# A change to a kernel

A Trainium2 kernel in Tile. Each change is traced through the code before it is run; then its result is given, and at the end why.

## The inputs

From the reference program:

~~~python
D_MODEL = 1024
BATCH = 1
SEQ = 1024
DEPTH = 2
HEAD_DIM = 64
N_A_LAYERS = DEPTH // 2
N_B_LAYERS = DEPTH - N_A_LAYERS
MAIN_W = (3 * D_MODEL) // 4
DIFF_HEADS = MAIN_W // (2 * HEAD_DIM)
DIFF_W = DIFF_HEADS * 2 * HEAD_DIM
SB_HEADS = MAIN_W // HEAD_DIM
SB_W = SB_HEADS * HEAD_DIM
MEM_HEADS = 4
MEM_LEN = 256
MEM_W = D_MODEL - MAIN_W
MEM_HEAD_DIM = MEM_W // MEM_HEADS
MIX_W = DIFF_W + MEM_W
A_IN = 3 * DIFF_W + MEM_W + MIX_W
B_IN = SB_W + MEM_W + MIX_W
ROPE_DIM = HEAD_DIM // 4
ROPE_THETA = 500000.0
BLOCK = 128
EPS = 1e-6
kernel_name = "yoco_diffattn_stickbreak_memory_hybrid"
_drawn_inputs = setup_inputs
def setup_inputs(seed: int = 0) -> dict:
    key = jax.random.key(seed)
    ks = jax.random.split(key, 24)
    nrm = lambda k, shape: jax.random.normal(k, shape, jnp.float32)
    gain = lambda k, shape: 1.0 + 0.02 * nrm(k, shape)
    s_in = D_MODEL ** -0.5
    return {
        "x": nrm(ks[0], (BATCH, SEQ, D_MODEL)),
        "mem": nrm(ks[1], (BATCH, MEM_LEN, D_MODEL)),
        "positions": jnp.broadcast_to(jnp.arange(SEQ, dtype=jnp.int32), (BATCH, SEQ)),
        "a_norm": gain(ks[2], (N_A_LAYERS, D_MODEL)),
        "a_w_in": nrm(ks[3], (N_A_LAYERS, D_MODEL, A_IN)) * s_in,
        "a_q_norm": gain(ks[4], (N_A_LAYERS, HEAD_DIM)),
        "a_k_norm": gain(ks[5], (N_A_LAYERS, HEAD_DIM)),
        "a_lambda_q1": 0.1 * nrm(ks[6], (N_A_LAYERS, HEAD_DIM)),
        "a_lambda_k1": 0.1 * nrm(ks[7], (N_A_LAYERS, HEAD_DIM)),
        "a_lambda_q2": 0.1 * nrm(ks[8], (N_A_LAYERS, HEAD_DIM)),
        "a_lambda_k2": 0.1 * nrm(ks[9], (N_A_LAYERS, HEAD_DIM)),
        "a_subln": gain(ks[10], (N_A_LAYERS, 2 * HEAD_DIM)),
        "a_w_out": nrm(ks[11], (N_A_LAYERS, MIX_W, D_MODEL)) * (MIX_W ** -0.5),
        "kv_norm": gain(ks[12], (D_MODEL,)),
        "w_kv_shared": nrm(ks[13], (D_MODEL, 2 * SB_W)) * s_in,
        "b_norm": gain(ks[14], (N_B_LAYERS, D_MODEL)),
        "b_w_in": nrm(ks[15], (N_B_LAYERS, D_MODEL, B_IN)) * s_in,
        "b_w_out": nrm(ks[16], (N_B_LAYERS, MIX_W, D_MODEL)) * (MIX_W ** -0.5),
        "mem_norm": gain(ks[17], (DEPTH, D_MODEL)),
        "mem_w_kv": nrm(ks[18], (DEPTH, D_MODEL, 2 * MEM_W)) * s_in,
        "mem_q_norm": gain(ks[19], (DEPTH, MEM_HEAD_DIM)),
        "mem_k_norm": gain(ks[20], (DEPTH, MEM_HEAD_DIM)),
    }
def setup_inputs(seed=0):
    import zlib
    import numpy as np
    out = dict(_drawn_inputs(seed))
    spreads = {}
    factors = {'a_norm': 3.328,
     'a_q_norm': 7.348,
     'a_k_norm': 6.316,
     'a_lambda_q1': 5.236,
     'a_lambda_k2': 8.0,
     'a_subln': 6.139,
     'kv_norm': 8.0,
     'b_norm': 8.0,
     'mem_norm': 8.0,
     'mem_q_norm': 8.0,
     'mem_k_norm': 8.0}
    for name, (base, spread) in spreads.items():
        noise = np.random.default_rng([zlib.crc32(name.encode()), seed]).standard_normal(out[name].shape)
        drawn = base * np.exp(spread * noise) if base else spread * noise
        out[name] = __import__('jax').numpy.asarray(drawn.astype(out[name].dtype))
    for name, factor in factors.items():
        out[name] = (out[name] * factor).astype(out[name].dtype)
    return out
~~~

## The kernel

This version passes the check below. Parts that the changes do not touch are left out, as marked.

~~~python
from contextlib import ExitStack
import concourse.bass as bass
import concourse.tile as tile
from concourse import mybir
from concourse._compat import with_exitstack
from concourse.masks import make_identity
F32 = mybir.dt.float32
F32R = mybir.dt.float32r
BF16 = mybir.dt.bfloat16
AF = mybir.ActivationFunctionType
ALU = mybir.AluOpType
AX = mybir.AxisListType
# ... lines 13 to 17 left out
NH = 6
TWO_PI = 6.283185307179586476925286766559
GA, GKV, GB, GM, GS = 0, 8, 16, 24, 40
def _parts(value, bits, n):
    import math
    out = []
    for _ in range(n):
        m, e = math.frexp(value)
        q = math.ldexp(math.floor(m * 2 ** bits), e - bits)
        out.append(q)
        value -= q
        if value <= 0.0:
            break
    return out
@with_exitstack
def trunk(ctx: ExitStack, tc: tile.TileContext, xT, memT, pos, gains, vecs, wA, wAm, wAg, wAo,
          wB, wBm, wBg, wBo, wM, invf, out):
    nc = tc.nc
    P = 128
    V, S, G, T = nc.vector, nc.scalar, nc.gpsimd, nc.tensor
# ... lines 38 to 44 stand in the diff
    ep = ctx.enter_context(tc.tile_pool(name="ep", bufs=4))
    wtp = ctx.enter_context(tc.tile_pool(name="wtp", bufs=2))
    wk = ctx.enter_context(tc.tile_pool(name="wk", bufs=2))
    sm = ctx.enter_context(tc.tile_pool(name="sm", bufs=4))
    slp = ctx.enter_context(tc.tile_pool(name="slp", bufs=4))
    drp = ctx.enter_context(tc.tile_pool(name="drp", bufs=1, space=bass.MemoryType.DRAM))
    psc = ctx.enter_context(tc.tile_pool(name="psc", bufs=3, space=PSUM))
    ppj = ctx.enter_context(tc.tile_pool(name="ppj", bufs=2, space=PSUM))
    ptr = ctx.enter_context(tc.tile_pool(name="ptr", bufs=3, space=PSUM))
    y_dr = [drp.tile([2, 8, P, 512], F32, name=f"y_dr{l}") for l in range(2)]
    x1_dr = drp.tile([2, P, 8, 512], F32, name="x1_dr")
    identF = cst.tile([P, P], F32, name="identF")
    make_identity(nc, identF)
    identR = cst.tile([P, P], F32R, name="identR")
    V.tensor_copy(identR, identF)
    identB = cst.tile([P, P], BF16, name="identB")
    V.tensor_copy(identB, identF)
    maskA = cst.tile([P, P], BF16, name="maskA")
    G.memset(maskA, 0.0)
    G.affine_select(out=maskA, in_=maskA, pattern=[[-1, P]], compare_op=ALU.is_ge, fill=NEG,
                    base=0, channel_multiplier=1)
    maskS = cst.tile([P, P], BF16, name="maskS")
    G.memset(maskS, 0.0)
    G.affine_select(out=maskS, in_=maskS, pattern=[[-1, P]], compare_op=ALU.is_gt, fill=NEG,
                    base=0, channel_multiplier=1)
    onesD = cst.tile([P, 1], F32, name="onesD")
    V.memset(onesD, 1.0 / 1024.0)
    onesV = cst.tile([P, 1], F32, name="onesV")
    V.memset(onesV, 1.0 / 128.0)
    mhalf = cst.tile([P, 8], F32, name="mhalf")
    V.memset(mhalf, -0.5)
# ... lines 76 to 86 stand in the diff
        return tc.high_priority(offset=off)
# ... lines 88 to 122 stand in the diff
    rb = cst.tile([P, 1024], F32, name="rb")
    def squares(a, x, first):
        if first:
            S.activation(a[:, 0, :], x, AF.Square)
# ... lines 127 to 133 stand in the diff
                hs[c] = hp.tile([P, 2, 8, 512], F32R, name="h", tag="h")
# ... lines 135 to 144 stand in the diff
                else:
                    g = gn[:, gbase + kt:gbase + kt + 1]
                    S.activation(h[:, 0, kt, :], xs[:, j, :], AF.Copy, scale=g)
                    V.scalar_tensor_tensor(h[:, 1, kt, :], xs[:, j, :], g, h[:, 0, kt, :].bitcast(F32),
                                           ALU.mult, ALU.subtract)
                if l == 0:
                    squares(st["a"], xs[:, j, :], kt == 0)
        r = r_t[l][:, 4 * c:4 * c + 4]
        def norms():
            ms = ptr.tile([P, 512], F32, name="ms", tag="tr")
            for b in range(4):
                T.matmul(ms[:, b:b + 1], st["a"][:, 0, b * P:(b + 1) * P], onesD, start=True, stop=True)
            V.tensor_scalar(r, ms[:, :4], EPS, None, ALU.add)
            rsqrt_pool(r, 4)
            for g in range(4):
                V.tensor_scalar(rq_t[l][:, 4 * c:4 * c + 4, g], r, 0.125 if g < 2 else 1.0, None, ALU.mult)
        def rows():
            t = ptr.tile([P, 512], F32, name="rows", tag="tr")
            for b in range(4):
# ... lines 164 to 178 stand in the diff
        big = TWO_PI * 4096.0
        V.tensor_scalar(m, ang, 1.0 / big, MAGIC, ALU.mult, ALU.add)
        V.tensor_scalar(m, m, MAGIC, None, ALU.subtract)
        for c in _parts(big, 7, 8):
            V.scalar_tensor_tensor(ang, m, -c, ang, ALU.mult, ALU.add)
        V.tensor_scalar(n, ang, 1.0 / TWO_PI, MAGIC, ALU.mult, ALU.add)
        V.tensor_scalar(n, n, MAGIC, None, ALU.subtract)
        for c in _parts(TWO_PI, 11, 4):
            V.scalar_tensor_tensor(ang, n, -c, ang, ALU.mult, ALU.add)
# ... lines 188 to 191 left out
        V.memset(hpi, TWO_PI / 4.0)
        S.activation(sn, ang, AF.Sin)
        S.activation(cs, ra, AF.Sin, scale=-1.0, bias=hpi)
        sn3 = sn.rearrange("p (b f) -> p b f", f=8)
        cs3 = cs.rearrange("p (b f) -> p b f", f=8)
        nsn = tab[:, 9, :]
        V.tensor_scalar(nsn, sn, -1.0, None, ALU.mult)
# ... lines 199 to 205 stand in the diff
                tt(V, cg[:, :, qk, sl], cs3, gv[:, sl].unsqueeze(1).broadcast_to([P, 8, 8]), ALU.mult)
                tt(V, sg[:, :, qk, sl], nsn3 if half == 0 else sn3,
                   gv[:, so].unsqueeze(1).broadcast_to([P, 8, 8]), ALU.mult)
# ... lines 209 to 215 stand in the diff
            tt(V, t[:, i, :], lv[:, 2 * i, :], lv[:, 2 * i + 1, :], ALU.mult)
        V.tensor_reduce(d, t, AX.X, ALU.add)
        S.activation(d, d, AF.Exp)
# ... lines 219 to 225 stand in the diff
        ss = sm.tile([P, 4], F32, name="ss", tag="ss")
        V.tensor_reduce(ss[:, :ng], sq[:, :ng * 64].rearrange("p (g d) -> p g d", d=64), AX.X, ALU.add)
        with urgent():
            G.tensor_scalar(ss[:, :ng], ss[:, :ng], 1.0 / 64.0, EPS, ALU.mult, ALU.add)
            rsqrt_pool(ss[:, :ng], ng)
            G.tensor_tensor(ss[:, :ng], ss[:, :ng], rq, ALU.mult)
        return ss
    def split_qk(A4, scale=None):
        nat = new_nat()
        kd = A4[:, 1, :, :].unsqueeze(2).broadcast_to([P, 2, 2, 64])
        kh = nat[:, 4:8, :].rearrange("p (c e) d -> p c e d", c=2)
        if scale is None:
            S.copy(nat[:, 0:4:3, :], A4[:, 0, :, :])
            S.copy(kh, kd)
        else:
            S.activation(nat[:, 0:4:3, :], A4[:, 0, :, :], AF.Copy, scale=scale)
            S.activation(kh, kd, AF.Copy, scale=scale)
        for i, (lo, hi) in enumerate(((1, 0), (8, 4))):
            o, a, h = nat[:, lo:lo + 2, :], A4[:, i, :, :], nat[:, hi:hi + 4:3, :].bitcast(F32)
            if scale is None:
                tt(G, o, a, h, ALU.subtract)
            else:
                V.scalar_tensor_tensor(o, a, scale, h, ALU.mult, ALU.subtract)
        return nat
    C512, C384, C256 = 648, 489, 327
    def merge(main, fill):
        tm, tf = sum(c for c, _ in main) or 1, sum(c for c, _ in fill) or 1
        i = j = 0
        dm = df = 0.0
        while i < len(main) or j < len(fill):
            if j >= len(fill) or (i < len(main) and dm / tm <= df / tf):
                c, f = main[i]
                i, dm = i + 1, dm + c
            else:
                c, f = fill[j]
                j, df = j + 1, df + c
            f()
# ... lines 263 to 266 left out
    def P_chunks(u, b, hs):
        st = {}
        def go(kt):
            if kt == 0:
                st["ps"] = ppj.tile([P, 512], F32, name="pq", tag="pj")
# ... lines 272 to 278 left out
    def first_P(u, hs):
        st = []
        def go(kt):
            if kt == 0:
                st.extend(psc.tile([P, 512], F32, name="pq0", tag="sc") for _ in range(3))
                st.append(ptr.tile([P, 512], F32, name="pq0", tag="tr"))
# ... lines 285 to 292 left out
    def gate_chunks(l, t, wf, hs, c):
        st = {}
        def go(kt):
            if kt == 0:
                st["ps"] = ppj.tile([P, 512], F32, name="pg", tag="pj")
            f, h, ps = wf[t], hs[c], st["ps"]
# ... lines 299 to 301 left out
            sl = slp.tile([P, 512], F32, name="sl", tag="sl")
# ... lines 303 to 313 left out
    def T_chunks(u, b):
        def keys():
            nat = u.nat[b]
# ... lines 317 to 322 left out
        def queries():
            nat = u.nat.pop(b)
# ... lines 325 to 335 left out
    def scores(u, c, b, i, mask):
        o, n = pieces_of(b)[i]
        rows = slice(64 * c, 64 * c + 64)
        q, k = u.q[b], u.k[i]
        last = o + n == (b + 1) * P
# ... lines 341 to 349 left out
    def to_wT(w, nk, wT, qo, k0=0):
# ... lines 351 to 358 left out
    def new_wT(n):
        return [wtp.tile([P, 2, 4, 256], F32R, name="wT", tag="wT") for _ in range(n)]
    def causal_wT(u, b, key):
        cc = b // 2
        ng = (2 * cc + 2 + 3) // 4
        def go(g):
            if b % 2 == 0 and g == 0:
                u.wT = new_wT(ng)
                k = 2 * cc + 1
                G.memset(u.wT[k // 4][:, :, k % 4, 0:P].bitcast(F32), 0.0)
            n = min(4, b + 1 - 4 * g)
            to_wT(u.w[key][:, g * 512:g * 512 + n * P], n, u.wT[g], (b % 2) * P)
# ... lines 371 to 375 left out
    def halves(l, t, c, P0, P1):
        tmp = wk.tile([P, 256], F32, name="tmp", tag="tmp")
        y = wk.tile([P, 256], F32, name="y", tag="y")
        S.copy(tmp[0:64, :], P0[64:128, :])
        S.copy(tmp[64:128, :], P1[0:64, :])
        tt(V, y[0:64, :], P0[0:64, :], tmp[0:64, :], ALU.add)
        tt(V, y[64:128, :], P1[64:128, :], tmp[64:128, :], ALU.add)
        tt(G, y, y, silu_cols(l, t, c), ALU.mult)
        store_y(l, t, c, y)
    rmem = cst.tile([P, 2], F32, name="rmem")
    rmq = cst.tile([P, 2, 4], F32, name="rmq")
    class MemUnit:
        n = 256
        def __init__(self, l):
            self.l = l
            self.nat, self.q, self.w = {}, {}, {}
        def kv_chunks(self):
            l = self.l
            st = {}
            def go(kt):
                if kt == 0:
# ... lines 397 to 406 stand in the diff
                V.scalar_tensor_tensor(hm[:, 1, :256], x, g, hm[:, 0, :256].bitcast(F32),
                                       ALU.mult, ALU.subtract)
                if l == 0:
                    acc, sq = st["acc"][:, 0, :], st["acc"][:, 1, :]
                    if kt == 0:
                        S.activation(acc, x, AF.Square)
# ... lines 413 to 419 stand in the diff
                        mm3(st["ps"][mb][:, 256 * i:256 * i + 256], (hm[:, 0, tok], hm[:, 1, tok]),
                            (ws[i][:, 0, :256], ws[i][:, 1, :256]),
                            kt == 0 and i == 0, kt == 7 and i == 1)
            def stats():
                if l == 0:
                    ms = ptr.tile([P, 512], F32, name="ms", tag="tr")
                    for b in range(2):
                        T.matmul(ms[:, b:b + 1], st["acc"][:, 0, b * P:(b + 1) * P], onesD, start=True, stop=True)
                    V.tensor_scalar(rmem, ms[:, :2], EPS, None, ALU.add)
                    rsqrt_pool(rmem, 2)
                    V.tensor_copy(rmq, rmem.unsqueeze(2).broadcast_to([P, 2, 4]))
# ... lines 431 to 438 stand in the diff
                    A3 = A.rearrange("p (g d) -> p g d", d=64)
                    tt(V, A3, ps[:, :256].rearrange("p (g d) -> p g d", d=64),
                       vb[:, 3 + 2 * l, :].unsqueeze(1).broadcast_to([P, 4, 64]), ALU.mult)
                    tt(V, A3, A3, rs[:, :4].unsqueeze(2).broadcast_to([P, 4, 64]), ALU.mult)
                    v3 = ps[:, 256:512].rearrange("p (g d) -> p g d", d=64)
                    S.activation(self.vm[:, mb, :, 0, :], v3, AF.Copy, scale=r)
# ... lines 445 to 456 stand in the diff
                m = slice(mb * P, mb * P + P)
# ... lines 458 to 464 stand in the diff
            A = wk.tile([P, 256], F32, name="A", tag="A")
            A3 = A.rearrange("p (g d) -> p g d", d=64)
            tt(V, A3, ps[:, :256].rearrange("p (g d) -> p g d", d=64),
               vb[:, 2 + 2 * l, :].unsqueeze(1).broadcast_to([P, 4, 64]), ALU.mult)
            tt(V, A3, A3, rs[:, :4].unsqueeze(2).broadcast_to([P, 4, 64]), ALU.mult)
            nat = new_nat()
            A4 = A.rearrange("p (a c d) -> p a c d", a=2, c=2)
            for i in range(2):
                S.copy(nat[:, 4 * i:4 * i + 4:3, :], A4[:, i, :, :])
                tt(G, nat[:, 4 * i + 1:4 * i + 3, :], A4[:, i, :, :],
                   nat[:, 4 * i:4 * i + 4:3, :].bitcast(F32), ALU.subtract)
            self.nat[b] = nat
        def T(self, b):
            def go():
                nat = self.nat.pop(b)
                ta = ptr.tile([P, 512], F32, name="ta", tag="tr")
                for h in range(4):
                    T.transpose(ta.bitcast(F32R)[:, h * P:(h + 1) * P], nat[:, 2 * h:2 * h + 2, :], identR)
                q = [qp.tile([P, 2, P], F32R, name="q", tag="q") for _ in range(2)]
                for i in range(2):
                    S.copy(q[i], ta[:, 256 * i:256 * i + 256].rearrange("p (g t) -> p g t", g=2))
                self.q[b] = q
            return [(224, go)]
        def S(self, b):
            st = {}
            def go(i):
                if i == 0:
                    st["e"] = ep.tile([P, 1032], F32, name="e", tag="e")
# ... lines 493 to 495 left out
                rows = slice(64 * i, 64 * i + 64)
# ... lines 497 to 503 left out
                for j in range(2):
                    sl = slice(j * 256, (j + 1) * 256)
                    S.activation(e[:, sl], sc[:, sl], AF.Exp, bias=nm[:, j:j + 1], accum_out=ls[:, j:j + 1])
                V.reciprocal(ls, ls)
                for j in range(2):
                    sl = slice(j * 256, (j + 1) * 256)
# ... lines 510 to 515 left out
        def W(self, b):
            def go(i):
                if b % 2 == 0 and i == 0:
                    self.wT = new_wT(2)
                to_wT(self.w[b][:, i * 512:(i + 1) * 512], 4, self.wT[i], (b % 2) * P)
                if i == 1:
                    self.w.pop(b)
            def av(i):
                t = ptr.tile([P, 512], F32, name="av", tag="tr")
                for h in range(2):
                    o = t[:, h * 256:(h + 1) * 256]
                    for kb in range(2):
                        st = self.vm[:, kb, 2 * i + h, :, :]
                        wt = self.wT[h][:, :, 2 * i + kb, :]
# ... lines 530 to 534 left out
    class DiffUnit:
        n = 384
        def __init__(self, h):
            self.h = h
            self.k, self.v, self.nat, self.q, self.w, self.l2 = [], [], {}, {}, {}, {}
        def evac(self, b, ps):
            if b % 4 == 0:
                self.k.append(kp.tile([P, 3, 512], F32R, name="k", tag="k"))
                self.v.append(vp.tile([P, 4, 2, P], F32R, name="v", tag="v"))
            r = r_t[0][:, b:b + 1]
# ... lines 545 to 553 stand in the diff
            for s in range(2):
                tt(V, B5[:, :, :, s, :], p5[:, :, :, 1 - s, :],
                   sg[:, b, :, 8 * s:8 * s + 8].unsqueeze(2).broadcast_to([P, 2, 2, 8]), ALU.mult)
            v = self.v[b // 4][:, b % 4, :, :]
            S.activation(v[:, 0, :], ps[:, 256:384], AF.Copy, scale=r)
            V.scalar_tensor_tensor(v[:, 1, :], ps[:, 256:384], r, v[:, 0, :].bitcast(F32),
                                   ALU.mult, ALU.subtract)
            tt(V, A3[:, :, 0:16], A3[:, :, 0:16], B.rearrange("p (g d) -> p g d", g=4), ALU.add)
            tt(V, A3, A3, rs[:, :4].unsqueeze(2).broadcast_to([P, 4, 64]), ALU.mult)
            self.nat[b] = split_qk(A.rearrange("p (a c d) -> p a c d", a=2, c=2))
        def T(self, b):
            return T_chunks(self, b)
        def S(self, b):
            L = (b + 1) * P
            ps = pieces_of(b)
            two = len(ps) == 2
            st = {"e": []}
            def go(c, i):
# ... lines 572 to 579 left out
                st["sc"].append(sc)
# ... lines 581 to 629 left out
                sp = ptr.tile([P, 512], F32, name="st", tag="tr")
# ... lines 631 to 645 left out
    class StickUnit:
# ... lines 647 to 650 left out
        def evac(self, b, ps):
            if b % 4 == 0:
                self.k.append(kp.tile([P, 3, 512], F32R, name="k", tag="k"))
                self.v.append(vp.tile([P, 4, 4, 64], F32R, name="v", tag="v"))
# ... lines 655 to 662 left out
        def S(self, bc):
            b, c = bc
            L = (b + 1) * P
            ps = pieces_of(b)
# ... lines 667 to 685 left out
            return [(scores_cost(n), lambda i=i: go(i)) for i, (o, n) in enumerate(ps)]
        def W(self, bc):
# ... lines 688 to 692 left out
            def av(k0, k1):
                if c == 0 and k0 == 0:
                    self.avt = wk.tile([P, 256], F32, name="avt", tag="tmp")
                if k0 == 0:
                    self.avp = ptr.tile([P, 512], F32, name="av", tag="tr")
                o = self.avp[:, :256]
                for kb in range(k0, k1):
                    v = self.v[kb // 4][:, kb % 4, 2 * c:2 * c + 2, :]
                    wt = self.wT[kb // 4][:, :, kb % 4, :]
# ... lines 702 to 705 left out
                if c == 0:
                    self.y = wk.tile([P, 256], F32, name="y", tag="y")
                tmp = self.avt
                lo, hi = (slice(0, 64), slice(64, 128))
                d, s_ = (lo, hi) if c == 0 else (hi, lo)
                S.copy(tmp[d, :], o[s_, :])
                tt(V, self.y[d, :], o[d, :], tmp[d, :], ALU.add)
                if c == 1:
# ... lines 714 to 720 stand in the diff
        def load(t):
# ... lines 722 to 739 stand in the diff
                    if m == 0:
                        st["a"] = ep.tile([P, 2, 512], F32, name="accs", tag="e")
                    squares(st["a"], res, m == 0)
                nc.sync.dma_start(x1_dr[c, :, m, :] if l == 0 else out[c, m], res)
        return ([(0, lambda t=t: load(t)) for t in ORDER],
                [(C512, lambda m=m, i=i: go(m, i)) for m in range(8) for i in range(8)])
# ... lines 746 to 763 stand in the diff
        for g, u in enumerate(groups):
            t = 6 if u is mem else u.h
            for b in range(8):
                n = 8 * g + b
                s = n - 3
                early = l == 0 and n < 4
                if g == 0:
# ... lines 771 to 788 stand in the diff
                if not early:
                    add(fills, s, P_chunks(u, b, hs))
                if b == 5 and g + 1 < len(groups):
                    add(fills, s, load_gate(6 if groups[g + 1] is mem else groups[g + 1].h))
                add(ts, 1 + n // 2 if early else n - 1, u.T(b))
                if isinstance(u, StickUnit):
                    if b % 2:
                        add(ss, n, [(u, (b - 1, 0)), (u, (b, 0))])
                        add(ss, n + 1, [(u, (b - 1, 1)), (u, (b, 1))])
# ... lines 798 to 820 stand in the diff
            main = list(early.get(n, []))
            ws, avs = [], []
            nf = []
            for u, a in ss.get(n - lag, []):
                r, av, fin = u.W(a)
                ws.append(r)
                avs.append(av)
                nf += fin
            sc = [u.S(a) for u, a in ss.get(n, [])]
            T_ = ts.get(n, [])
            flat = lambda x: [z for y in x for z in y]
            if l == 0:
                sc = flat(sc)
                main += flat(ws) + fins[:1] + T_ + sc[:2] + flat(avs) + sc[2:] + fins[1:]
            else:
                order = (ws[:1] + [T_] + sc[:1] + ws[1:2] + sc[1:2] + avs + sc[2:] + ws[2:])
                main += flat(order)
            fins = nf
            merge(main, fills.get(n, []) + tail.get(n, []))
# ... lines 840 to 865 stand in the diff
    f = {k: np.asarray(v) for k, v in inputs.items()}
    c = np.ascontiguousarray
    def kt(w):
        return w.reshape(8, 128, -1).transpose(1, 0, 2)
    def mt(w):
        return c(w.reshape(8, 128, 8, 128).transpose(2, 1, 0, 3))
    a = {}
    x = f["x"][0]
    a["xT"] = c(x.reshape(2, 512, 8, 128).transpose(0, 3, 2, 1))
    a["memT"] = c(kt(f["mem"][0].T))
    a["pos"] = c(f["positions"][0].reshape(8, 128).T)
    cols = [f["a_norm"][0], f["kv_norm"], f["b_norm"][0], f["mem_norm"][0], f["mem_norm"][1]]
    a["gains"] = c(np.concatenate([v.reshape(8, 128).T for v in cols] + [f["a_subln"][0][:, None]], axis=1))
    a["vecs"] = c(np.stack([f["a_q_norm"][0], f["a_k_norm"][0], f["mem_q_norm"][0], f["mem_k_norm"][0],
# ... lines 880 to 883 left out
    for h in range(6):
        s = [w[:, o + k * 384 + h * 64:o + k * 384 + h * 64 + 64] for o in (0, 768) for k in (0, 1)]
        heads.append(kt(np.concatenate(s + [w[:, 1536 + h * 128:1536 + h * 128 + 128]], axis=1)))
# ... lines 887 to 889 left out
    a["wAo"] = mt(f["a_w_out"][0])
# ... lines 891 to 903 left out
def kernel(**inputs):
# ... lines 905 to 912 left out
    for name in _INS:
        a = lay[name]
        arrays[f"in_{name}_dram"] = a
        args.append(nc.dram_tensor(f"in_{name}_dram", a.shape, _mybir.dt.from_np(a.dtype), kind="ExternalInput").ap())
    args.append(nc.dram_tensor("out_0_dram", (2, 8, 128, 512), _mybir.dt.from_np(_np.dtype("float32")), kind="ExternalOutput").ap())
# ... lines 918 to 923 left out
~~~

## The check

Each version is built for the chip and then run in the instruction-level simulator with its race detector on. The run must end, and the outputs must be finite and agree with the reference within bounds. A version can fail by a data race, a semaphore race, a deadlock, NaN or inf, wrong values, a read of memory that it has not written, or a refusal by the build. The simulator fills memory that was never written with NaN and refuses most reads of bytes that still belong to an earlier tile. Tile gives a tile its slot at its first write; tiles of one tag take their slots in the order in which the code first writes them, while other ready work may be reordered; a deadlock over slots is found when the kernel is built.

## Change 1, to the kernel above

~~~diff
--- before.py
+++ after.py
@@ -38,7 +38,7 @@
     cst = ctx.enter_context(tc.tile_pool(name="cst", bufs=1))
     hp = ctx.enter_context(tc.tile_pool(name="hp", bufs=2))
     wp = ctx.enter_context(tc.tile_pool(name="wp", bufs=11))
-    rawp = ctx.enter_context(tc.tile_pool(name="rawp", bufs=3))
+    rawp = ctx.enter_context(tc.tile_pool(name="rawp", bufs=4))
     kp = ctx.enter_context(tc.tile_pool(name="kp", bufs=3))
     vp = ctx.enter_context(tc.tile_pool(name="vp", bufs=3))
     qp = ctx.enter_context(tc.tile_pool(name="qp", bufs=6))
@@ -76,11 +76,11 @@
     zero1 = cst.tile([P, 1], F32, name="zero1")
     V.memset(zero1, 0.0)
     gn = cst.tile([P, 41], F32, name="gn")
-    nc.sync.dma_start(gn, gains)
+    nc.scalar.dma_start(gn, gains)
     vb = cst.tile([P, 6, 64], F32, name="vb")
-    nc.sync.dma_start(vb, vecs[0:6].partition_broadcast(P))
+    nc.scalar.dma_start(vb, vecs[0:6].partition_broadcast(P))
     pos_i = cst.tile([P, 8], mybir.dt.int32, name="pos_i")
-    nc.sync.dma_start(pos_i, pos)
+    nc.scalar.dma_start(pos_i, pos)
     def tt(eng, out_, a, b, op):
         eng.tensor_tensor(out_, a, b, op)
     def urgent(off=HP):
@@ -88,35 +88,36 @@
     def rsqrt_pool(t, n):
         with urgent():
             G.tensor_tensor(t, t, mhalf[:, :n], ALU.pow)
-    def load_w(src, n, gcols=None, act=False):
-        raw = rawp.tile([P, 384], F32, name="raw", tag="raw")
+    def load_w(src, n, gcols=(), way="pool"):
+        raw = rawp.tile([P, 512], F32, name="raw", tag="raw")
         nc.sync.dma_start(raw[:, :n], src)
         w = wp.tile([P, 2, 384], F32R, name="w", tag="w")
-        for a, b, g in gcols or ():
+        if way == "vector" and gcols:
+            for a, b, g in gcols:
+                S.activation(w[:, 0, a:b], raw[:, a:b], AF.Copy, scale=g)
+                V.scalar_tensor_tensor(w[:, 1, a:b], raw[:, a:b], g, w[:, 0, a:b].bitcast(F32),
+                                       ALU.mult, ALU.subtract)
+            return w
+        for a, b, g in gcols:
             G.tensor_scalar(raw[:, a:b], raw[:, a:b], g, 0.0, ALU.mult, ALU.add)
-        if act:
+        if way == "pool":
+            G.tensor_scalar(w[:, 0, :n], raw[:, :n], 1.0, 0.0, ALU.mult, ALU.add)
+        else:
             S.copy(w[:, 0, :n], raw[:, :n])
-        else:
-            G.tensor_scalar(w[:, 0, :n], raw[:, :n], 1.0, 0.0, ALU.mult, ALU.add)
-        tt(G, w[:, 1, :n], raw[:, :n], w[:, 0, :n].bitcast(F32), ALU.subtract)
+        tt(V if way == "vector" else G, w[:, 1, :n], raw[:, :n], w[:, 0, :n].bitcast(F32), ALU.subtract)
         return w
-    def load_group(src, n, gbase=None):
-        ws = []
-        for kt in range(8):
-            gc = None
-            if gbase is not None:
-                gc = [(a, b, gn[:, g + kt:g + kt + 1]) for a, b, g in gbase]
-            ws.append(load_w(src[:, kt, :], n, gc))
-        return ws
-    def load_packed(src, gbase=None, act=False):
+    def load_group(src, n, gbase=(), ways=("pool",) * 8):
+        return [load_w(src[:, kt, :], n, [(a, b, gn[:, g + kt:g + kt + 1]) for a, b, g in gbase], ways[kt])
+                for kt in range(8)]
+    def load_packed(src, gbase=None, way="pool"):
         ws = []
         flat = src.rearrange("p k m -> p (k m)")
         for i, k0 in enumerate((0, 3, 6)):
             n = min(3, 8 - k0)
-            gc = None
+            gc = ()
             if gbase is not None:
                 gc = [(j * P, (j + 1) * P, gn[:, gbase + k0 + j:gbase + k0 + j + 1]) for j in range(n)]
-            ws.append(load_w(flat[:, k0 * P:(k0 + n) * P], n * P, gc, act))
+            ws.append(load_w(flat[:, k0 * P:(k0 + n) * P], n * P, gc, way))
         return lambda part, kt: ws[kt // 3][:, part, (kt % 3) * P:(kt % 3 + 1) * P]
     r_t = [cst.tile([P, 8], F32, name=f"r_t{l}") for l in range(2)]
     rq_t = [cst.tile([P, 8, 4], F32, name=f"rq_t{l}") for l in range(2)]
@@ -127,7 +128,7 @@
         else:
             S.activation(a[:, 1, :], x, AF.Square)
             tt(V, a[:, 0, :], a[:, 0, :], a[:, 1, :], ALU.add)
-    def load_x(src, c, gbase, l, hs, st=None):
+    def load_x(src, c, gbase, l, hs, pool, m, st=None):
         st = {} if st is None else st
         def piece(i):
             if i == 0:
@@ -135,10 +136,10 @@
                 if l == 0:
                     st["a"] = ep.tile([P, 2, 512], F32, name="accs", tag="e")
             h = hs[c]
-            xs = ep.tile([P, 2, 512], F32, name="xs", tag="e")
-            nc.sync.dma_start(xs, src[:, 2 * i:2 * i + 2, :])
-            for j in range(2):
-                kt = 2 * i + j
+            xs = pool.tile([P, m, 512], F32, name="xs", tag="wT" if pool is wtp else "e")
+            nc.sync.dma_start(xs, src[:, m * i:m * i + m, :])
+            for j in range(m):
+                kt = m * i + j
                 if gbase is None:
                     S.copy(h[:, 0, kt, :], xs[:, j, :])
                     tt(V, h[:, 1, kt, :], xs[:, j, :], h[:, 0, kt, :].bitcast(F32), ALU.subtract)
@@ -164,15 +165,15 @@
                 T.matmul(t[:, b * P:(b + 1) * P], r[:, b:b + 1].broadcast_to([P, P]), identF,
                          start=True, stop=True)
             S.copy(rb[:, c * 512:(c + 1) * 512], t)
-        return [(0, lambda i=i: piece(i)) for i in range(4)], [(40, norms), (880, rows)]
-    cg = cst.tile([P, 8, 2, 64], F32, name="cg")
+        return [(0, lambda i=i: piece(i)) for i in range(8 // m)], [(40, norms), (880, rows)]
+    cg = cst.tile([P, 8, 2, 16], F32, name="cg")
     sg = cst.tile([P, 8, 2, 16], F32, name="sg")
     def rope_tables():
         tab = ep.tile([P, 12, 64], F32, name="tab", tag="e")
         pf, ang, m, n, ra, sn, cs = (tab[:, i, :] for i in range(7))
         V.tensor_copy(pf[:, :8], pos_i)
         inv = tab[:, 7, :8]
-        nc.sync.dma_start(inv, invf.partition_broadcast(P))
+        nc.scalar.dma_start(inv, invf.partition_broadcast(P))
         tt(V, ang.rearrange("p (b f) -> p b f", f=8), pf[:, :8].unsqueeze(2).broadcast_to([P, 8, 8]),
            inv.unsqueeze(1).broadcast_to([P, 8, 8]), ALU.mult)
         MAGIC = 12582912.0
@@ -199,7 +200,6 @@
         nsn3 = nsn.rearrange("p (b f) -> p b f", f=8)
         for qk in range(2):
             gv = vb[:, qk, :]
-            V.tensor_copy(cg[:, :, qk, 16:64], gv[:, 16:64].unsqueeze(1).broadcast_to([P, 8, 48]))
             for half in range(2):
                 sl = slice(half * 8, half * 8 + 8)
                 so = slice(8 - half * 8, 16 - half * 8)
@@ -209,7 +209,7 @@
     nlam = cst.tile([P, 1], F32, name="nlam")
     def lambdas():
         lv = ep.tile([P, 6, 64], F32, name="lv", tag="e")
-        nc.sync.dma_start(lv[:, 0:4, :], vecs[6:10].partition_broadcast(P))
+        nc.scalar.dma_start(lv[:, 0:4, :], vecs[6:10].partition_broadcast(P))
         t = lv[:, 4:6, :]
         d = sm.tile([P, 2], F32, name="ld", tag="ld", bufs=1)
         for i in range(2):
@@ -219,7 +219,7 @@
         tt(V, nlam, d[:, 1:2], d[:, 0:1], ALU.subtract)
         V.tensor_scalar(nlam, nlam, LAMBDA_INIT, None, ALU.subtract)
     def new_nat():
-        return wk.tile([P, 10, 64], F32R, name="nat", tag="nat")
+        return wk.tile([P, 10, 64], F32R, name="nat", tag="nat", bufs=2)
     def head_rs(ps, ng, rcol, rq):
         sq = wk.tile([P, 256], F32, name="sq", tag="sq")
         S.activation(sq[:, :ng * 64], ps[:, :ng * 64], AF.Square, scale=rcol)
@@ -397,10 +397,9 @@
                     st["ps"] = [ppj.tile([P, 512], F32, name="pm", tag="pj") for _ in range(2)]
                     if l == 0:
                         st["acc"] = ep.tile([P, 2, 256], F32, name="accm", tag="e")
-                if kt % 4 == 0:
-                    st["x"] = ep.tile([P, 4, 256], F32, name="xm", tag="e")
-                    nc.sync.dma_start(st["x"], memT[:, kt:kt + 4, :])
-                x = st["x"][:, kt % 4, :]
+                xm = rawp.tile([P, 512], F32, name="raw", tag="raw")
+                x = xm[:, :256]
+                nc.sync.dma_start(x, memT[:, kt, :])
                 g = gn[:, GM + 8 * l + kt:GM + 8 * l + kt + 1]
                 hm = wp.tile([P, 2, 384], F32R, name="hm", tag="w")
                 S.activation(hm[:, 0, :256], x, AF.Copy, scale=g)
@@ -413,7 +412,7 @@
                     else:
                         S.activation(sq, x, AF.Square)
                         tt(V, acc, acc, sq, ALU.add)
-                ws = [load_w(wM[l, :, kt, 256 * i:256 * i + 256], 256, act=True) for i in range(2)]
+                ws = [load_w(wM[l, :, kt, 256 * i:256 * i + 256], 256, way="both") for i in range(2)]
                 for mb in range(2):
                     tok = slice(mb * P, mb * P + P)
                     for i in range(2):
@@ -431,8 +430,12 @@
                 self.km = kp.tile([P, 6, 256], F32R, name="km", tag="k")
                 self.vm = vp.tile([P, 2, 4, 2, 64], F32R, name="vm", tag="v")
                 st["nat"] = []
+                raw = ep.tile([P, 2, 512], F32, name="kvm", tag="e")
+                with urgent():
+                    for mb in range(2):
+                        S.copy(raw[:, mb, :], st["ps"][mb])
                 for mb in range(2):
-                    ps = st["ps"][mb]
+                    ps = raw[:, mb, :]
                     r = rmem[:, mb:mb + 1]
                     rs = head_rs(ps, 4, r, rmq[:, mb, :])
                     A = wk.tile([P, 256], F32, name="A", tag="A")
@@ -445,12 +448,14 @@
                     V.scalar_tensor_tensor(self.vm[:, mb, :, 1, :], v3, r, self.vm[:, mb, :, 0, :].bitcast(F32),
                                            ALU.mult, ALU.subtract)
                     st["nat"].append(A3)
-            def turn(mb, i):
+            def prep(mb, i):
                 A3 = st["nat"][mb][:, 2 * i:2 * i + 2, :]
-                nat = new_nat()
+                nat = st["t", mb, i] = new_nat()
                 S.copy(nat[:, 0:4, :].rearrange("p (h e) d -> p h e d", e=2),
                        A3.unsqueeze(2).broadcast_to([P, 2, 2, 64]))
                 tt(G, nat[:, 4:6, :], A3, nat[:, 0:4:2, :].bitcast(F32), ALU.subtract)
+            def turn(mb, i):
+                nat = st["t", mb, i]
                 ta = ptr.tile([P, 512], F32, name="ta", tag="tr")
                 for h in range(3):
                     T.transpose(ta.bitcast(F32R)[:, h * P:(h + 1) * P], nat[:, 2 * h:2 * h + 2, :], identR)
@@ -458,7 +463,8 @@
                 S.copy(self.km[:, 2 * i:2 * i + 2, m], ta[:, :256].rearrange("p (g t) -> p g t", g=2))
                 S.copy(self.km[:, 4 + i, m], ta[:, 256:384])
             return ([(4 * C256, lambda kt=kt: go(kt)) for kt in range(8)] + [(0, stats)],
-                    [(170, lambda mb=mb, i=i: turn(mb, i)) for mb in range(2) for i in range(2)])
+                    [[(c, lambda f=f, mb=mb, i=i: f(mb, i)) for mb in range(2) for i in range(2)]
+                     for c, f in ((0, prep), (170, turn))])
         def evac(self, b, ps):
             l = self.l
             rs = head_rs(ps, 4, r_t[l][:, b:b + 1], rq_t[l][:, b, 0:1].broadcast_to([P, 4]))
@@ -545,9 +551,12 @@
             rs = head_rs(ps, 4, r, rq_t[0][:, b, :])
             A = wk.tile([P, 256], F32, name="A", tag="A")
             B = wk.tile([P, 64], F32, name="B", tag="B")
-            tt(V, A.rearrange("p (a c d) -> p a c d", a=2, c=2),
-               ps[:, :256].rearrange("p (a c d) -> p a c d", a=2, c=2),
-               cg[:, b, :, :].unsqueeze(2).broadcast_to([P, 2, 2, 64]), ALU.mult)
+            A4 = A.rearrange("p (a c d) -> p a c d", a=2, c=2)
+            p4 = ps[:, :256].rearrange("p (a c d) -> p a c d", a=2, c=2)
+            tt(V, A4[:, :, :, 16:64], p4[:, :, :, 16:64],
+               vb[:, 0:2, 16:64].unsqueeze(2).broadcast_to([P, 2, 2, 48]), ALU.mult)
+            tt(V, A4[:, :, :, 0:16], p4[:, :, :, 0:16],
+               cg[:, b, :, :].unsqueeze(2).broadcast_to([P, 2, 2, 16]), ALU.mult)
             A3 = A.rearrange("p (g d) -> p g d", d=64)
             B5 = B.rearrange("p (a c s d) -> p a c s d", a=2, c=2, s=2)
             p5 = ps[:, :256].rearrange("p (a c s d) -> p a c s d", a=2, c=2, d=8)
@@ -714,7 +723,7 @@
                     tt(G, self.y, self.y, silu_cols(1, self.h, cc), ALU.mult)
                     store_y(1, self.h, cc, self.y)
             return r, [(436, lambda k=k: av(k, k + 2)) for k in range(0, b + 1, 2)], []
-    ORDER = (0, 6, 7, 1, 2, 3, 4, 5)
+    ORDER = (0, 1, 2, 3, 4, 5, 6, 7)
     def out_proj(l, c, wo):
         st = {}
         x1_st[c] = st
@@ -722,18 +731,18 @@
             if "y" not in st:
                 st["y"] = hp.tile([P, 2, 8, 512], F32R, name="yh", tag="h")
             yh = st["y"]
-            ys = slp.tile([P, 512], F32, name="ys", tag="sl")
+            ys = rawp.tile([P, 512], F32, name="raw", tag="raw")
             nc.sync.dma_start(ys, y_dr[l][c, t])
             S.copy(yh[:, 0, t, :], ys)
             tt(V, yh[:, 1, t, :], ys, yh[:, 0, t, :].bitcast(F32), ALU.subtract)
         def go(m, i):
             if i == 0:
-                st["f", m] = load_packed(wo[m], act=True)
+                st["f", m] = load_packed(wo[m], way="both")
                 st["ps", m] = ppj.tile([P, 512], F32, name="po", tag="pj")
             f, yh, ps, kt = st["f", m], st["y"], st["ps", m], ORDER[i]
             mm3(ps, (f(0, kt), f(1, kt)), (yh[:, 0, kt, :], yh[:, 1, kt, :]), i == 0, i == 7)
             if i == 7:
-                res = slp.tile([P, 512], F32, name="res", tag="sl")
+                res = rawp.tile([P, 512], F32, name="raw", tag="raw")
                 nc.sync.dma_start(res, (xT[c] if l == 0 else x1_dr[c])[:, m, :])
                 tt(V, res, ps, res, ALU.add)
                 if l == 0:
@@ -746,18 +755,18 @@
     def plan(l, mem, hs):
         wq, wg, wm = (wA, wAg, wAm) if l == 0 else (wB, wBg, wBm)
         gl = None if l == 0 else GB
-        gm = None if l == 0 else [(0, 256, GB)]
-        gh = None if l == 0 else [(0, 128, GB), (128, 384, GKV)]
+        gm = () if l == 0 else [(0, 256, GB)]
+        gh = () if l == 0 else [(0, 128, GB), (128, 384, GKV)]
         U = DiffUnit if l == 0 else StickUnit
-        groups = [U(0), mem] + [U(h) for h in range(1, NH)]
+        groups = [U(h) for h in range(NH)] + [mem]
         wf, fills, ts, ss = {}, {}, {}, {}
         def add(d, n, items):
             d.setdefault(n, []).extend(items)
         def load_gate(t):
             return [(0, lambda: wf.__setitem__(t, load_packed(wg[t], gl)))]
-        def load_u(u):
+        def load_u(u, ways=("pool",) * 8):
             def go():
-                u.ws = load_group(wm, 256, gm) if u is mem else load_group(wq[u.h], 384, gh)
+                u.ws = load_group(wm, 256, gm) if u is mem else load_group(wq[u.h], 384, gh, ways)
             return [(0, go)]
         def gates(t):
             return gate_chunks(l, t, wf, hs, 0) + gate_chunks(l, t, wf, hs, 1)
@@ -771,18 +780,22 @@
                     if b == 0:
                         if l == 0:
                             a, e = first_P(u, hs)
-                            add(fills, 0, start0(u, wq[0], a) + e + load_gate(0))
+                            s0, s1 = start0(u, wq[0], a, load_gate(0))
                             gs = gates(0)
-                            add(fills, 1, gs[:8] + late0 + gs[8:])
+                            add(fills, 0, s0 + e + gs[:8] + s1)
+                            add(fills, 1, gs[8:])
                         else:
-                            add(fills, s, load_u(u) + load_gate(0))
+                            first[l] = load_u(u, ("vector", "vector", "vector", "pool") * 2)
+                            add(fills, s, load_gate(0))
                     if l == 1 and b == 3:
                         add(fills, s, gates(0))
                 elif b == 0:
                     gs = gates(t)
-                    if u is mem and l == 0:
+                    if u is mem:
                         a, e = mem.kv_chunks()
-                        gs = a + gs[:8] + e + gs[8:]
+                        p, e = e
+                        gs = (a + gs[:8] + p[:2] + gs[8:11] + e[:1] + p[2:3] + gs[11:13] + e[1:2] + p[3:]
+                              + gs[13:15] + e[2:3] + gs[15:] + e[3:])
                     add(fills, s, gs + load_u(u))
                 elif b == 4 and u is mem:
                     add(fills, s, load_gate(7) + gates(7))
@@ -798,23 +811,22 @@
                 else:
                     add(ss, 2 + n // 2 if early else n, [(u, b)])
         return fills, ts, ss
-    def start0(u, wq, products):
-        pieces, stats = load_x(xT[0], 0, GA, 0, hs0)
-        pieces1, stats1 = load_x(xT[1], 1, GA, 0, hs0)
+    def start0(u, wq, products, more):
+        pieces, stats = load_x(xT[0], 0, GA, 0, hs0, ep, 2)
+        pieces1, stats1 = load_x(xT[1], 1, GA, 0, hs0, wtp, 4)
         u.ws = []
         def w(kt):
             u.ws.append(load_w(wq[:, kt, :], 384))
-        r = []
+        r = [(0, rope_tables)]
         for kt in range(8):
             if kt % 2 == 0:
                 r.append(pieces[kt // 2])
             r.append((0, lambda kt=kt: w(kt)))
             r.append(products[kt])
-        r += [(0, rope_tables), (0, lambdas)] + stats + pieces1
-        late0.extend(stats1)
-        return r
-    def run_layer(l, mem, hs, early, tail):
-        fills, ts, ss = plan(l, mem, hs)
+        return r + more + pieces1 + stats + [(0, lambdas)], stats1
+    first = {}
+    def run_layer(l, mem, planned, early, tail):
+        fills, ts, ss = planned
         fins = []
         lag = 2 - l
         for n in range(min(fills), max(ss) + lag + 2):
@@ -840,26 +852,25 @@
         for _, f in fins:
             f()
     x1_st = {}
-    hs0, hs1, late0 = [None, None], [None, None], []
+    hs0, hs1 = [None, None], [None, None]
     mems = [MemUnit(0), MemUnit(1)]
     NS = 8 * (NH + 1)
-    def ends(l, wo, extra):
+    def ends(l, wo):
         load0, go0 = out_proj(l, 0, wo)
         load1, go1 = out_proj(l, 1, wo)
-        first = go0[0:7] + go0[8:15]
-        rest = [go0[7], go0[15]] + go0[16:]
-        tail = {NS - 4: load0[:-1], NS - 3: extra, NS - 2: first, NS - 1: load0[-1:] + rest[:12],
-                NS: load1[:-1] + rest[12:24], NS + 1: rest[24:36]}
-        return tail, rest[36:], load1[-1:], go1
-    kv1, turn1 = mems[1].kv_chunks()
-    tail, go0, last, go1 = ends(0, wAo, kv1)
-    run_layer(0, mems[0], hs0, {}, tail)
-    p0, s0 = load_x(x1_dr[0], 0, None, 1, hs1, x1_st[0])
-    p1, s1 = load_x(x1_dr[1], 1, None, 1, hs1, x1_st[1])
-    merge([], last + go0 + p0 + go1[:24] + turn1 + s0[:1] + go1[24:32] + s0[1:] + go1[32:])
+        tail = {NS - 5: load0[:6], NS - 3: go0[0:6] + go0[8:14],
+                NS - 2: load0[6:] + [x for m in range(2) for x in go0[8 * m + 6:8 * m + 8]] + go0[16:24],
+                NS - 1: go0[24:36], NS: load1[:6] + go0[36:48], NS + 1: go0[48:56]}
+        return tail, go0[56:], load1[6:], go1
+    tail, go0, last, go1 = ends(0, wAo)
+    run_layer(0, mems[0], plan(0, mems[0], hs0), {}, tail)
+    planned = plan(1, mems[1], hs1)
+    p0, s0 = load_x(x1_dr[0], 0, None, 1, hs1, ep, 2, x1_st[0])
+    p1, s1 = load_x(x1_dr[1], 1, None, 1, hs1, ep, 2, x1_st[1])
+    merge([], last + go0 + p0 + go1[:24] + s0[:1] + go1[24:32] + s0[1:] + go1[32:57] + first[1] + go1[57:])
     merge([], p1)
-    tail, go0, last, go1 = ends(1, wBo, [])
-    run_layer(1, mems[1], hs1, {-1: s1[:1], 0: s1[1:]}, tail)
+    tail, go0, last, go1 = ends(1, wBo)
+    run_layer(1, mems[1], planned, {-1: s1[:1], 0: s1[1:]}, tail)
     merge([], last + go0 + go1)
 def _layout(inputs):
     import numpy as np
~~~

### Trace

1. Hunks in order:
 - `rawp` goes from 3 to 4 buffers, and constant loads move to `nc.scalar`.
 - `load_w` gets `way`, and its raw tile becomes `[P, 512]`.
 - `load_group` and `load_packed` are rewritten.
 - `load_x` takes a pool and a piece size.
 - `cg` shrinks to 16 columns, and the rope constant copy goes.
 - `nat` states `bufs=2`.
 - `xm` moves to tag `raw`.
 - `stats` copies PSUM into a `kvm` tile (tag `e`).
 - `turn` is split into `prep` and `turn`.
 - The `DiffUnit` evac multiply is split.
 - `ORDER` becomes plain; `ys` and `res` move to tag `raw`.
 - `mem` becomes the last group, both layers' memory keys are computed in `plan`, and `first[1]` preloads weights.
 - `start0`, `ends` and the tail are rescheduled.

2. Space. `rawp` was 3×1536 = 4608 and is now 4×2048 = 8192, so +3584. `cg` was 8·2·64·4 = 4096 and is now 1024, so −3072. Net +512 bytes. Printed tiles:
 - raw 8192, ep 4·4128 = 16512, hp 65536, wp 11·3072 = 33792, kp 18432, vp 12288, qp 6144, wtp 16384;
 - wk about 13824 (sq, A, tmp, y, nat, B), slp 8192, constants about 10100.

 The sum is about 209,400 against about 208 KiB. Some tags are left out, so the total is not exact, but nothing printed exceeds it.

3. `load_w`. With `"vector"`, columns (0,128) and (128,384) cover all 384: ACT writes the scaled high part, and DVE subtracts it from raw×g. This matches the old value. `"both"` is the old `act=True`. `gm = ()` gives an empty list, so the loop is skipped. All operands are SBUF from partition 0. Closed.

4. Evac. `A4[:, :, :, 16:64]` uses `vb[:, 0:2, 16:64]`, rows q_norm and k_norm, exactly what the removed copy put into `cg`. Columns 0:16 come from `cg`, still filled by both `half` trips. Together they write all 64 columns before `A3` is read, with one PSUM input each. Closed.

5. Start. `rope_tables` comes first, so `cg` precedes the evacs. `s0` ends with the second x half, `stats` and lambdas, then `e` (evacs), `gs[:8]` and `s1`. Norms for c=0 precede the evacs; rows for c=1 precede `gs[8:]` and `P_chunks(u,4)` in fills 1. The second half's `xs` is 4·512·4 = 8192 bytes, equal to a `wT` tile, and its two pieces fit two slots; `new_wT` comes first at iteration 4. Tag `e` there: tab, accs0, xs, then accs1 with accs0 still held leaves two slots for lv and xs. Could evacs b=2,3 block? Their `nat` waits for T(b0), T(b1) in iteration 1, with `pq0` holding one `tr` slot; ms and rows cycle through the other two and need no `nat`. No cycle.

6. Weight slots (11). At start 8 + gate 3 = 11. `first[1]` sits after `go1[56]`, which is (m=7, i=0) with its 3 tiles: 3+8 = 11. The layer's `load_gate(0)` then takes those 3 after `go1[63]`. `plan(1)` runs before `first[1]` is read, and the same `u` object receives `ws`. At iteration 45, gate 6 holds 3 and U5's 8 are free after fills 44; each kv trip takes 3. Holds.

7. Does `prep` deadlock on `nat` (2 slots)? At iteration 45, nat(46) is held until T in main 45 and nat(47) until main 46. So p0 takes nat(46)'s slot; p1, coded before turn 0, can find none until turn 0 frees p0. Turn 0 needs only p0 and a `tr` slot; the `tr` tiles coded before it are from W, T(46), av and, in layer 0, `ms`, none needing p1. p2 is freed by turn 1, p3 by turn 2, and mem's first `nat` by turn 3. T(46) is early in main, while p0 stands near 65% of the fill cost (10464+5184 of about 24100). The chain drains. The two `A` tiles are held until p1 and p3, and the next `A` is coded later.

8. `kvm` in tag `e`. Layer 0 at 45: w43 is released by the leading `ws`; w44, accm and two score tiles make four. accm's last read, the ms matmul, precedes `kvm`, so its slot returns. Layer 1 has no accm. StickUnit's tile lines are left out; but `kvm` drains through ACT, DVE and Pool without needing any main work. `km` and `vm`: U5 holds two of three `k` and `v` slots, and U4's are dead by 41. `rmem` is written in layer 0 and read in layer 1. Closed.

9. Gate tiles (`sl`, 4). gates(7) in fills 49 needs U5's c=1 tile, freed by W at 49. That W needs no `pj` slot. Earlier units have two tiles each in flight. No cycle.

10. Out projection, first half. `load0[:6]` stands at 51; U5's b=3 is n=43, W 45, fin 46, so y 0..5 is stored. `hp`: hs0[0] is last read by gates(7) at 49, so `yh` gets its slot at 51. At 53, m=0 and m=1 open two `pj` tiles for i=0..5; the last memory P is in fills 52 and gates(7) in 49, so none competes. At 54, `load0[6:]` precedes i=6,7, which close both before m=2. Items 24:36, 36:48, 48:56 and 56: follow without gap or repeat.

11. Is y 6,7 stored before `load0[6:]`? Memory b=3 is n=51, with W at 53 in layer 0 and 52 in layer 1. A store made in `av` precedes iteration 54. Only a store deferred into a fin would follow the zero-cost load in code, since `merge` takes a fill after the first costly main item. The store call in `MemUnit.W` is left out, so the point is not fully closed. The matmul body in `av(i)` with both halves in one tile suits an immediate `halves`, but that is not printed.

12. Second half: `load1[:6]` at 56, U5's last fin at 50; `load1[6:]` runs after the layer. Layer 1's loop reaches 57, so tail NS+1 runs. hs0[1] ends at 52. `h` order is yh0, yh1, hs1[0], hs1[1], each after its predecessor's last use.

13. `raw` as a shared tag: `res` waits for matmuls whose weights came through earlier raws; later raws wait behind it, and none feeds it. `xm` plus two weight raws use three of four slots. Closed.

14. Weighing. No certain fault is printed. The riskiest new access is `load0[6:]` reading `y_dr` at 54, which the printed lines order only by the iteration number 53 of `u.W(a)`, with the store itself unseen; next come the `nat` chain, closed by `turn` needing only its own `prep`, and the space margin. The forecast is a pass.

Verdict before the run: it passes the check (chance of passing: 80 in 100).

### Result

The version passed the check.

## Why change 1 passed

A near version deadlocked:

~~~text
DeadlockException: Deadlock detected!
Tile ys_7379 (needed by I-7380, InstDMACopy from kernel.py::731) is waiting for a slot of tag 'sl' of pool 'slp' (bufs=4); all of that tag's slots are held by sl_6152, sl_6528, sl_7050, sl_7098.
Tile w_7793 (needed by I-7794, InstTensorCopy from kernel.py::98) is waiting for a slot of tag 'w' (without tag= or offset=, a tile's tag is its name) of pool 'wp' (bufs=11); all of that tag's slots are held by w_7503, w_7508, w_7513, w_7579, w_7584, w_7589, w_7695, w_7700, w_7705, w_7783, w_7788.
[cut]
~~~

From that version to this one (the hunks that bear on the fault; 12 others are left out):

~~~diff
--- before.py
+++ after.py
@@ -89,33 +89,34 @@
         with urgent():
             G.tensor_tensor(t, t, mhalf[:, :n], ALU.pow)
-    def load_w(src, n, gcols=None, act=False):
-        raw = rawp.tile([P, 384], F32, name="raw", tag="raw")
+    def load_w(src, n, gcols=(), way="pool"):
+        raw = rawp.tile([P, 512], F32, name="raw", tag="raw")
         nc.sync.dma_start(raw[:, :n], src)
         w = wp.tile([P, 2, 384], F32R, name="w", tag="w")
-        for a, b, g in gcols or ():
+        if way == "vector" and gcols:
+            for a, b, g in gcols:
+                S.activation(w[:, 0, a:b], raw[:, a:b], AF.Copy, scale=g)
+                V.scalar_tensor_tensor(w[:, 1, a:b], raw[:, a:b], g, w[:, 0, a:b].bitcast(F32),
+                                       ALU.mult, ALU.subtract)
+            return w
+        for a, b, g in gcols:
             G.tensor_scalar(raw[:, a:b], raw[:, a:b], g, 0.0, ALU.mult, ALU.add)
-        if act:
+        if way == "pool":
+            G.tensor_scalar(w[:, 0, :n], raw[:, :n], 1.0, 0.0, ALU.mult, ALU.add)
+        else:
             S.copy(w[:, 0, :n], raw[:, :n])
-        else:
-            G.tensor_scalar(w[:, 0, :n], raw[:, :n], 1.0, 0.0, ALU.mult, ALU.add)
-        tt(G, w[:, 1, :n], raw[:, :n], w[:, 0, :n].bitcast(F32), ALU.subtract)
+        tt(V if way == "vector" else G, w[:, 1, :n], raw[:, :n], w[:, 0, :n].bitcast(F32), ALU.subtract)
         return w
-    def load_group(src, n, gbase=None):
-        ws = []
-        for kt in range(8):
-            gc = None
-            if gbase is not None:
-                gc = [(a, b, gn[:, g + kt:g + kt + 1]) for a, b, g in gbase]
-            ws.append(load_w(src[:, kt, :], n, gc))
-        return ws
-    def load_packed(src, gbase=None, act=False):
+    def load_group(src, n, gbase=(), ways=("pool",) * 8):
+        return [load_w(src[:, kt, :], n, [(a, b, gn[:, g + kt:g + kt + 1]) for a, b, g in gbase], ways[kt])
+                for kt in range(8)]
+    def load_packed(src, gbase=None, way="pool"):
         ws = []
         flat = src.rearrange("p k m -> p (k m)")
         for i, k0 in enumerate((0, 3, 6)):
             n = min(3, 8 - k0)
-            gc = None
+            gc = ()
             if gbase is not None:
                 gc = [(j * P, (j + 1) * P, gn[:, gbase + k0 + j:gbase + k0 + j + 1]) for j in range(n)]
-            ws.append(load_w(flat[:, k0 * P:(k0 + n) * P], n * P, gc, act))
+            ws.append(load_w(flat[:, k0 * P:(k0 + n) * P], n * P, gc, way))
         return lambda part, kt: ws[kt // 3][:, part, (kt % 3) * P:(kt % 3 + 1) * P]
     r_t = [cst.tile([P, 8], F32, name=f"r_t{l}") for l in range(2)]
@@ -728,5 +732,5 @@
                 st["y"] = hp.tile([P, 2, 8, 512], F32R, name="yh", tag="h")
             yh = st["y"]
-            ys = slp.tile([P, 512], F32, name="ys", tag="sl")
+            ys = rawp.tile([P, 512], F32, name="raw", tag="raw")
             nc.sync.dma_start(ys, y_dr[l][c, t])
             S.copy(yh[:, 0, t, :], ys)
@@ -734,10 +738,10 @@
         def go(m, i):
             if i == 0:
-                st["f", m] = load_packed(wo[m], act=True)
+                st["f", m] = load_packed(wo[m], way="both")
                 st["ps", m] = ppj.tile([P, 512], F32, name="po", tag="pj")
             f, yh, ps, kt = st["f", m], st["y"], st["ps", m], ORDER[i]
             mm3(ps, (f(0, kt), f(1, kt)), (yh[:, 0, kt, :], yh[:, 1, kt, :]), i == 0, i == 7)
             if i == 7:
-                res = slp.tile([P, 512], F32, name="res", tag="sl")
+                res = rawp.tile([P, 512], F32, name="raw", tag="raw")
                 nc.sync.dma_start(res, (xT[c] if l == 0 else x1_dr[c])[:, m, :])
                 tt(V, res, ps, res, ALU.add)
~~~

The risky place is `load0[:6]`, now placed at iteration 51 while the memory unit, moved to the end by `groups = [U(h) for h in range(NH)] + [mem]`, still has gates in flight. `gate_chunks` makes one `sl` tile per half, so t=6 and t=7 make four, equal to `slp`'s `bufs=4`. By the schedule the first half's tiles are needed until memory block 3 (n=51), whose `W` comes at 53 in layer 0 and 52 in layer 1. A load of `y` at 51 that needs an `sl` slot must therefore wait for that later work.

The near version had that: `ys = slp.tile(... tag="sl")`. Its message names `ys_7379` waiting for `sl`, all four held. All four holders are named `sl`, the name of the gate tiles, and not `ys` or `res`; the near version's own order of fills is not printed. `w_7793` waits too, and its 11 holders fit three packs and part of a fourth. Likely these are output-projection weights whose matmuls wait for `yh`; the rest of the cycle is cut.

Here `ys` and `res` use `rawp`'s `raw` tag, and `raw` is widened to 512 to hold them. The slot rule comes from the message. The original kept `ys` in `sl` safely, since its last unit was `U(5)`, with gates 6 and 7 done earlier.

On a chip. No chip run of this version is shown, and a pass in the simulator leaves that open.

The trace in hindsight. The step that came nearest was 9, which counted the gate tiles, with 13, which cleared the `raw` tag. Neither said why `ys` had to leave `sl`: at iteration 51 all four `sl` slots belong to t=6 and t=7. So the real risk was only partly closed. Step 13 argues for `res` and `xm` and does not discuss `ys`. Step 11 rested on the unprinted store in `MemUnit.W`; the pass settles that doubt for this schedule. Step 2's total omits left-out tags; the build's acceptance settles the space. Step 8 left StickUnit's tile lines open, also settled by the pass.

To carry over. When a reorder makes a load run while another unit still holds tiles of the same tag, count that tag's live tiles at that iteration; if they fill `bufs` and are freed only by later work that itself waits behind the load, one cure is to move the load to a tag whose tiles drain without later work.
